# A change to a kernel

A Trainium2 kernel in Tile. Each change is traced through the code before it is run; then its result is given, and at the end why.

## The inputs

From the reference program:

~~~python
D_MODEL = 2048
BATCH = 1
SEQ = 256
DEPTH = 1
S5_WIDTH = D_MODEL // 2
S5_GROUP = 16
S5_GROUPS = S5_WIDTH // S5_GROUP
S5_STATE = 64
S5_DT_MIN = 0.001
S5_DT_MAX = 0.1
DN_HEADS = 8
DN_DK = 128
DN_DV = 128
DN_QK_WIDTH = DN_HEADS * DN_DK
DN_V_WIDTH = DN_HEADS * DN_DV
DN_CONV = 4
DN_CHUNK = 64
DN_DT_MIN = 0.001
DN_DT_MAX = 0.1
FFN_DIM = 5632
FFN_CONV = 3
NORM_EPS = 1e-6
OFF_U = S5_WIDTH
OFF_QKV = OFF_U + 2 * DN_QK_WIDTH + DN_V_WIDTH
OFF_Z = OFF_QKV + DN_V_WIDTH
OFF_BETA = OFF_Z + DN_HEADS
OFF_ALPHA = OFF_BETA + DN_HEADS
OFF_GS = OFF_ALPHA + D_MODEL
N_IN = OFF_GS + D_MODEL
SPLITS = [OFF_U, OFF_QKV, OFF_Z, OFF_BETA, OFF_ALPHA, OFF_GS]
D_MIX = D_MODEL
D_POOL = D_MIX // 2
POOL_WINDOWS = (2, 4, 8, 16)
N_POOL_GROUPS = len(POOL_WINDOWS)
POOL_GROUP_DIM = D_POOL // N_POOL_GROUPS
D_GLA = D_MIX - D_POOL
GLA_HEADS = 4
GLA_DV = D_GLA // GLA_HEADS
GLA_DK_TOTAL = D_GLA // 2
GLA_DK = GLA_DK_TOTAL // GLA_HEADS
GLA_GATE_RANK = 16
CHUNK = 64
D_FF = 5632
def setup_inputs(seed=0):
    out = dict(first_inputs(seed))
    for name, value in second_inputs(seed + 1).items():
        if name != "x":
            out[name + "_2"] = value
    return out
def setup_inputs(seed=0):
    import zlib
    import numpy as np
    out = dict(_drawn_inputs(seed))
    spreads = {}
    factors = {'mix_norm_w': 3.553,
     's5_log_dt': 32.184,
     's5_a_re': 64.0,
     's5_a_im': 32.008,
     's5_b_re': 44.0,
     's5_b_im': 46.04,
     's5_c_re': 44.688,
     's5_c_im': 45.016,
     'dn_norm_w': 7.213,
     'ffn_norm_w': 3.218,
     'ffn1_norm_2': 3.116,
     'b_alpha_2': 8.0,
     'gla_norm_2': 22.491,
     'ffn2_norm_2': 8.0,
     'final_norm_2': 8.491,
     'pool_scale_2': 3.169}
    for name, (base, spread) in spreads.items():
        noise = np.random.default_rng([zlib.crc32(name.encode()), seed]).standard_normal(out[name].shape)
        drawn = base * np.exp(spread * noise) if base else spread * noise
        out[name] = __import__('jax').numpy.asarray(drawn.astype(out[name].dtype))
    for name, factor in factors.items():
        out[name] = (out[name] * factor).astype(out[name].dtype)
    return out
~~~

## The kernel

This version passes the check below. Parts that the changes do not touch are left out, as marked.

~~~python
import math
from contextlib import ExitStack
import numpy as np
import concourse.bass as bass
import concourse.tile as tile
from concourse import mybir
from concourse._compat import with_exitstack
F32 = mybir.dt.float32
F32R = mybir.dt.float32r
I32 = mybir.dt.int32
AF = mybir.ActivationFunctionType
ALU = mybir.AluOpType
PSUM = bass.MemoryType.PSUM
P = 128
T = 256
D = 2048
KT = D // P
EPS = 1e-6
HEADS = 8
FT = 44
NS = 32
PC = {}
# ... lines 23 to 31 left out
NPC = _n
CC = {}
# ... lines 34 to 37 left out
NCC = _n
NC1 = P
@with_exitstack
def tile_kernel(ctx: ExitStack, tc: tile.TileContext, A, out, cfg=None):
    nc = tc.nc
    act, dve, pe, pool_e, sp = nc.scalar, nc.vector, nc.tensor, nc.gpsimd, nc.sync
    cfg = cfg or {}
    stop = cfg.get("stop")
    const = ctx.enter_context(tc.tile_pool(name="const", bufs=1))
    wp = ctx.enter_context(tc.tile_pool(name="wp", bufs=3))
    hp = ctx.enter_context(tc.tile_pool(name="hp", bufs=2))
    xp = ctx.enter_context(tc.tile_pool(name="xp", bufs=1))
    ev = ctx.enter_context(tc.tile_pool(name="ev", bufs=2))
    pg = ctx.enter_context(tc.tile_pool(name="pg", bufs=4, space=PSUM))
    px = ctx.enter_context(tc.tile_pool(name="px", bufs=4, space=PSUM))
    def bank():
        return px.tile([P, 512], F32, tag="side", name="side")
    def v3(ap, b):
        return ap.rearrange("p (a b) -> p a b", b=b)
    prm = const.tile([P, NPC], F32, name="prm")
    def quarter(q, name, keep=None):
        t = xp.tile([P, 4, T], F32, tag=f"x{q}", name=f"{name}{q}")
        if keep is not None:
            keep.append(t)
        return [t[:, i, :] for i in range(4)]
    def load_w(src, n=1024):
        raw = wp.tile([P, n], F32, tag="wr", bufs=cfg.get("wr", 4), name="wr")
        sp.dma_start(out=raw, in_=src)
        return raw
    x0, xq0 = [], []
    for q in range(4):
        t = xp.tile([P, 4, T], F32, tag=f"x{q}", name=f"x{q}")
# ... lines 70 to 72 left out
        if q == 0:
            sp.dma_start(out=prm, in_=A["prm"])
            raw0 = [load_w(A["w_u"][i]) for i in range(2)]
    def par(name, i=0, n=1):
        o, _ = PC[name]
        return prm[:, o + i : o + i + n]
    ones_mean = const.tile([P, P], F32, name="ones_mean")
    pool_e.memset(ones_mean, 1.0 / D)
    ones = const.tile([P, P], F32, name="ones")
    pool_e.memset(ones, 1.0)
    epst = const.tile([P, 2], F32, name="epst")
    pool_e.memset(epst[:, 0:1], EPS)
    pool_e.memset(epst[:, 1:2], EPS * EPS * P)
    warm = const.tile([P, 2], F32, name="warm")
    def warm_sqrt():
        act.activation(warm, epst, AF.Sqrt)
    warm_sqrt()
    ident = const.tile([P, P], F32, name="ident")
    sp.dma_start(out=ident, in_=A["ident"])
    def split_w(src, n=1024):
        raw = load_w(src, n)
        hi = wp.tile([P, n], F32R, tag="wh", bufs=cfg.get("wh", 3), name="wh")
        lo = wp.tile([P, n], F32R, tag="wl", bufs=cfg.get("wl", 3), name="wl")
        with tc.high_priority(offset=cfg.get("hpo", 600)):
            act.copy(out=hi, in_=raw)
            dve.tensor_tensor(out=lo, in0=raw, in1=hi.bitcast(F32), op=ALU.subtract)
        return hi, lo
    def split_x(dst, src):
        act.copy(out=dst[:, 0, :], in_=src)
        dve.tensor_tensor(out=dst[:, 1, :], in0=src, in1=dst[:, 0, :].bitcast(F32), op=ALU.subtract)
    def mm3(ps, wh, wl, xt, first, last):
        pe.matmul(ps, wl, xt[:, 0, :], start=first, stop=False)
        pe.matmul(ps, wh, xt[:, 1, :], start=False, stop=False)
        pe.matmul(ps, wh, xt[:, 0, :], start=False, stop=last)
    slices = [0]
    def gemm(srcs, xts):
        ps = pg.tile([P, T], F32, tag="pt", name="pt")
        n = len(xts)
        k = 0
        for s in srcs:
            hi, lo = split_w(s)
            h3, l3 = v3(hi, P), v3(lo, P)
            for j in range(8):
                mm3(ps, h3[:, j, :], l3[:, j, :], xts[k], k == 0, k == n - 1)
                k += 1
                if slices[0] and k % 4 == 0:
                    pump(slices[0] / 4 * 16 / 16)
        return ps
    def gemm2(srcs, xts):
        ps = pg.tile([P, 2, T], F32, tag="pt", name="pt2")
# ... lines 123 to 133 left out
    def low_half(ps, scale=1.0):
        t = ev.tile([P, T], F32, tag="e0", bufs=3, name="lowh")
        act.activation(t, ps[:, 1, :], AF.Copy, scale=scale)
        return t
    def join(o, ps):
        add(o, ps[:, 0, :], low_half(ps))
    def gemm_f32(raws, xs):
        ps = pg.tile([P, T], F32, tag="pt", name="pt")
        for i, raw in enumerate(raws):
            r3 = v3(raw, P)
            for j in range(8):
                k = 8 * i + j
                pe.matmul(ps, r3[:, j, :], xs[k], start=k == 0, stop=k == len(xs) - 1)
        return ps
    def rsqrt(r, s, t):
        act.activation(r, s, AF.Sqrt)
        dve.reciprocal(out=r, in_=r)
        mul(t, s, r)
        mul(t, t, r)
        ts(t, t, -0.5, ALU.mult, 1.5, ALU.add)
        mul(r, r, t)
    def rstd_of(acc, pre=None, ps=None):
# ... lines 156 to 158 left out
        r = ev.tile([P, T], F32, tag="rstd", bufs=2, name="rstd")
        a = ev.tile([P, T], F32, tag="e0", bufs=3, name="ra")
        b = ev.tile([P, T], F32, tag="e1", bufs=3, name="rb")
# ... lines 162 to 169 left out
    def square(k, xk, acc):
        if k == 0:
            act.activation(acc, xk, AF.Square)
        else:
            sq = ev.tile([P, T], F32, tag="sq", name="sq")
            act.activation(sq, xk, AF.Square)
            dve.tensor_tensor(out=acc, in0=acc, in1=sq, op=ALU.add)
    def rstd_tok(acc, pre=None, sb=True):
# ... lines 178 to 180 left out
        c = ev2.tile([P, 4, 2], F32, tag="rc", bufs=2, name="rc")
# ... lines 182 to 192 left out
        rd = ev2.tile([P, 2, P], F32, tag="rdg", bufs=1, name="rdg")
# ... lines 194 to 199 left out
        b = ev.tile([P, T], F32, tag="rstd", bufs=2, name="rstd")
        act.copy(out=b, in_=pb[:, :T])
        return b, r
    class Norm:
        def __init__(self):
            self.acc = None
        def add(self, k, xk):
            if k == 0:
                self.acc = new_acc()
            square(k, xk, self.acc)
            if k == KT - 2:
                act.activation(warm, self.acc[:, 0:2], AF.Sqrt)
        def rstd(self):
            return rstd_tok(self.acc)[0]
    def norm_block(k, xk, gain):
        g = par(gain, k)
        h = hp.tile([P, 2, T], F32R, tag=f"h{k}", name=f"h{k}")
        act.activation(h[:, 0, :], xk, AF.Copy, scale=g)
        dve.scalar_tensor_tensor(out=h[:, 1, :], in0=xk, scalar=g, in1=h[:, 0, :].bitcast(F32),
                                 op0=ALU.mult, op1=ALU.subtract)
        return h
    def new_acc():
        return ev2.tile([P, T], F32, tag="acc", bufs=2, name="acc")
    def scratch(i, shape, name):
        return hp.tile(shape, F32, tag=f"h{8 + i}", name=name)
    lanes = [[], []]
    side = lanes[0]
    credit = [0.0]
    def pump(n):
        credit[0] += n
        while credit[0] >= 1.0:
            credit[0] -= 1.0
            for lane in lanes:
                while lane:
                    try:
                        next(lane[0])
                        break
                    except StopIteration:
                        lane.pop(0)
    def drain():
        while any(lanes):
            pump(1)
    def mul(o, a, b):
        dve.tensor_tensor(out=o, in0=a, in1=b, op=ALU.mult)
    def add(o, a, b):
        dve.tensor_tensor(out=o, in0=a, in1=b, op=ALU.add)
    def sub(o, a, b):
        dve.tensor_tensor(out=o, in0=a, in1=b, op=ALU.subtract)
    def ts(o, a, s1, op0, s2=None, op1=None):
        if op1 is None:
            dve.tensor_scalar(out=o, in0=a, scalar1=s1, scalar2=None, op0=op0)
        else:
            dve.tensor_scalar(out=o, in0=a, scalar1=s1, scalar2=s2, op0=op0, op1=op1)
    def stt(o, a, s, b, op0, op1):
        dve.scalar_tensor_tensor(out=o, in0=a, scalar=s, in1=b, op0=op0, op1=op1)
    MAGIC = 12582912.0
# ... lines 256 to 275 left out
    def log1p_exp_negabs(o, src, tmp):
        e, z, z2 = o, tmp(), tmp()
        act.activation(e, src, AF.Abs)
        act.activation(e, e, AF.Exp, scale=-1.0)
        ts(z, e, 2.0, ALU.add)
        dve.reciprocal(out=z, in_=z)
        mul(z, z, e)
        mul(z2, z, z)
        ts(o, z2, 2.0 / 17.0, ALU.mult)
        for k in range(7, 0, -1):
            stt(o, o, 2.0 / (2 * k + 1), z2, ALU.add, ALU.mult)
        stt(o, o, 2.0, z, ALU.add, ALU.mult)
    def wsrc(name, b, n=2):
        return [A[name][n * b + i] for i in range(n)]
    mctx = ExitStack()
    mp = mctx.enter_context(tc.tile_pool(name="mp", bufs=1))
# ... lines 292 to 294 left out
    for q in range(4):
        sq = [hp.tile([P, 2, T], F32, tag=f"h{2 * q + i}", name="sq0") for i in range(2)]
# ... lines 297 to 303 left out
    u = mp.tile([P, 8, T], F32, tag="g0", name="u")
# ... lines 305 to 310 left out
    for k in range(KT):
        h = hp.tile([P, 2, T], F32R, tag=f"h{k}", name=f"h{k}")
# ... lines 313 to 315 left out
    def gemm_u():
        for b in range(nu, 8):
            ps = gemm(wsrc("w_u", b), hs)
            act.copy(out=u[:, b, :], in_=ps)
    ys = [None] * 8
    def put_ys(kt):
        y = hp.tile([P, 2, T], F32R, tag=f"h{kt if kt < 4 else kt + 4}", name=f"ys{kt}")
        split_x(y, u[:, kt, :])
        ys[kt] = y
    cst = mctx.enter_context(tc.tile_pool(name="cst", bufs=1))
    cs_t = [cst.tile([P, NC1], F32, name="cs_t")]
    sp.dma_start(out=cs_t[0], in_=A["cst"][:, :NC1])
    def con(name, i=0, n=P):
        o = CC[name][0] + i * P
        return cs_t[0][:, o : o + n] if o < NC1 else cs_t[1][:, o - NC1 : o - NC1 + n]
    ea = cst.tile([P, 8], F32, name="ea")
    s5ctx = ExitStack()
    sp_ = s5ctx.enter_context(tc.tile_pool(name="s5", bufs=2))
    def s5():
# ... lines 335 to 337 left out
        def tmp(dt=F32, w=NS):
            i = cnt[0]
            cnt[0] += 1
            t = pts[i // 12][:, cw * (i % 12) : cw * (i % 12) + w]
            return t if dt is F32 else t.bitcast(dt)
        lr, li = par("s5_re", 0, NS), par("s5_im", 0, NS)
        dts = tmp(w=40)
        ldt = tmp(w=40)
        dve.tensor_copy(out=ldt[:, :NS], in_=par("log_dt", 0, NS))
        dve.tensor_copy(out=ldt[:, NS:], in_=par("a_log", 0, 8))
        exp_acc(dts, ldt, lambda dt=F32: tmp(dt, 40))
        dve.tensor_copy(out=ea, in_=dts[:, NS:])
        dt = dts[:, :NS]
        mag = cst.tile([P, NS], F32, name="mag")
        z = tmp()
        mul(z, lr, dt)
        exp_acc(mag, z, tmp)
        yield
        th, n, r, q2, odd, r2, s, c = (tmp() for _ in range(8))
        mul(th, li, dt)
# ... lines 358 to 393 left out
        mul(co, co, q2)
        yield
        nr, ni, den, kr, ki = th, n, r, tmp(), tmp()
        mul(nr, mag, co)
# ... lines 398 to 411 left out
        pw = cst.tile([P, 3, 8, NS], F32, name="pw")
        def unit(l, cc, ss):
            mul(t1, cc, cc)
            mul(t2, ss, ss)
            add(t1, t1, t2)
            ts(t1, t1, -0.5, ALU.mult, 1.5, ALU.add)
            mul(pw[:, 0, l, :], cc, t1)
            mul(pw[:, 1, l, :], ss, t1)
            ts(pw[:, 2, l, :], pw[:, 1, l, :], -1.0, ALU.mult)
        unit(0, co, so)
        for l in range(1, 8):
# ... lines 423 to 428 left out
            unit(l, co, so)
        yield
        cc_ = mp.tile([P, NS, 2, 32], F32, tag="z", name="cmat")
        sp.dma_start(out=cc_, in_=A["s5_c"])
        w = mp.tile([P, 2, NS, 32], F32, tag="g1", name="wsm")
# ... lines 434 to 444 left out
        stt(cc_[:, :, 1, :], ta, -1.0, tb, ALU.mult, ALU.subtract)
        yield
        wr, wi = w[:, 0], w[:, 1]
        dve.memset(wr[:, :, 0:1], 1.0)
        dve.memset(wi[:, :, 0:1], 0.0)
        for l in range(5):
# ... lines 451 to 459 left out
            add(wi[:, :, n_ : 2 * n_], ta, tb)
        yield
        for kt in range(8):
            xa = [scratch(j, [P, 2, T], "xa") for j in range(4)]
            xb = [scratch(4 + j, [P, 2, T], "xb") for j in range(4)]
            for j in range(4):
                s_ = 4 * kt + j
                bm = sp_.tile([P, 2, P], F32, tag="bm", bufs=2, name="bm")
                sp.dma_start(out=bm, in_=A["s5_b"][s_])
                pb = bank()
                p2 = v3(pb, T)
                for c in range(2):
                    pe.matmul(p2[:, c, :], bm[:, c, :], u[:, kt, :], start=True, stop=True)
                wt = sp_.tile([P, 2, T], F32, tag="wt", name="wt")
                act.copy(out=wt[:, :, 0:32], in_=w[:, :, s_, :])
                for l in range(5, 8):
                    n_ = 1 << l
                    tm = sp_.tile([P, 2, P], F32, tag="tm", name="tm")
                    cc1, ss1, ns1 = (pw[:, i, l, s_ : s_ + 1] for i in range(3))
                    act.activation(tm[:, 0, :n_], wt[:, 0, :n_], AF.Copy, scale=cc1)
                    act.activation(tm[:, 1, :n_], wt[:, 0, :n_], AF.Copy, scale=ss1)
                    stt(wt[:, 0, n_ : 2 * n_], wt[:, 1, :n_], ns1, tm[:, 0, :n_], ALU.mult, ALU.add)
                    stt(wt[:, 1, n_ : 2 * n_], wt[:, 1, :n_], cc1, tm[:, 1, :n_], ALU.mult, ALU.add)
                yield
                wre = wt[:, 0, :].unsqueeze(1).to_broadcast([P, 2, T])
                wim = wt[:, 1, :].unsqueeze(1).to_broadcast([P, 2, T])
                t1, t2 = (hp.tile([P, 2, T], F32, tag=f"h{i}", name="t12") for i in (3 * (j % 2), 1))
# ... lines 487 to 489 left out
                sub(t1[:, 1, :], t1[:, 1, :], t2[:, 0, :])
                yield
                zz = hp.tile([P, 2, T], F32, tag="h2", name="zz")
                mb = mag[:, s_ : s_ + 1].to_broadcast([P, T])
# ... lines 494 to 497 left out
                mul(xb[j], zz, wim)
                yield
            yp = bank()
            cre, cim = cc_[:, 4 * kt : 4 * kt + 4, 0, :], cc_[:, 4 * kt : 4 * kt + 4, 1, :]
            cneg = sp_.tile([P, 4, 32], F32, tag="cneg", bufs=1, name="cneg")
            act.activation(cneg, cre, AF.Copy, scale=-1.0)
            for i, (cm, xx) in enumerate(((cre, [t[:, 0, :] for t in xa]), (cneg, [t[:, 1, :] for t in xb]),
                                          (cim, [t[:, 1, :] for t in xa]), (cim, [t[:, 0, :] for t in xb]))):
                for j in range(4):
                    pe.matmul(yp[32 * j : 32 * j + 32, :T], cm[:, j, :], xx[j],
                              start=i == 0, stop=i == 3, tile_position=(0, 32 * j))
            y = u[:, kt, :]
            stt(y, y, par("s5_d", kt), yp[:, :T], ALU.mult, ALU.add)
            act.activation(y, y, AF.Gelu)
            yield
    side.append(s5())
    pump(cfg.get("pre", 5))
    gemm_u()
    if stop == "s5":
        drain()
        o = ev.tile([P, 8, T], F32, tag="dbg", bufs=1, name="dbg")
# ... lines 519 to 525 left out
    def conv(ps, rstd, taps, n, dst):
        e = ps
        if rstd is not None:
            e = cpool[0].tile([P, T], F32, tag="e3", bufs=2, name="ce")
            join(e, ps)
            mul(e, e, rstd)
        act.activation(dst, e, AF.Copy, scale=taps(n - 1))
        for i in range(1, n):
            stt(dst[:, i:], e[:, : T - i], taps(n - 1 - i), dst[:, i:], ALU.mult, ALU.add)
    rate, rate2 = cfg.get("rate", 2), cfg.get("rate2", 4)
    qk, vv = [], []
    man = ExitStack()
    for hd in range(HEADS):
        if hd == cfg.get('m0', 1):
            man.enter_context(tc.manual_schedule(engines={mybir.EngineType.PE}))
        t = mp.tile([P, 2, T], F32, tag=f"qk{hd}", name=f"qk{hd}")
        v = mp.tile([P, T], F32, tag=f"v{hd}", name=f"v{hd}")
        for part, dst in ((0, t[:, 1, :]), (1, t[:, 0, :]), (2, v)):
            b = 3 * hd + part
            if b == cfg.get("dly", 4):
                slices[0] = rate
            if b % cfg.get("nat", 100) == cfg.get("nat", 100) - 1:
                ps = gemm_f32([load_w(s) for s in wsrc("w_qkv", b)], x0)
            else:
                ps = gemm(wsrc("w_qkv", b), hs)
            act.copy(out=dst, in_=ps)
        qk.append(t)
        vv.append(v)
    raw = wp.tile([P, KT * 16], F32, tag="wr", bufs=cfg.get("wr", 4), name="wba")
    sp.dma_start(out=raw, in_=A["w_ba"])
    bh = wp.tile([P, KT * 16], F32R, tag="wh", bufs=cfg.get("wh", 3), name="wbah")
    bl = wp.tile([P, KT * 16], F32R, tag="wl", bufs=cfg.get("wl", 3), name="wbal")
    act.copy(out=bh, in_=raw)
    sub(bl, raw, bh.bitcast(F32))
    ps = pg.tile([P, T], F32, tag="pt", name="pt")
    for k in range(KT):
        mm3(ps[:16, :], v3(bh, 16)[:, k, :], v3(bl, 16)[:, k, :], hs[k], k == 0, k == KT - 1)
    ba = cst.tile([16, T], F32, name="ba")
    act.copy(out=ba, in_=ps[:16, :])
    beta = cst.tile([P, 2, 8], F32, name="beta")
    gc = cst.tile([P, 2, 8], F32, name="gc")
    ngc = cst.tile([P, 2, 8], F32, name="ngc")
    negc = cst.tile([P, 2, 8], F32, name="negc")
    etl = cst.tile([P, 8], F32, name="etl")
    def dn_gates():
        pt = bank()
        p3 = v3(pt[:, :32], 16)
        for t in range(2):
            pe.transpose(p3[:, t, :], ba[:, P * t : P * t + P], ident[:16, :16])
        sm = cst.tile([P, 6, 2, 8], F32, name="sm")
        act.activation(beta, p3[:, :, 0:8], AF.Sigmoid)
        xa, g = sm[:, 0], sm[:, 1]
        add(xa, p3[:, :, 8:16], par("dt_bias", 0, 8).unsqueeze(1).to_broadcast([P, 2, 8]))
        cnt = [2]
        def tmp():
            cnt[0] += 1
            return sm[:, cnt[0] - 1].rearrange("p a b -> p (a b)")
        x2, g2 = (a.rearrange("p a b -> p (a b)") for a in (xa, g))
        log1p_exp_negabs(g2, x2, tmp)
        stt(g2, x2, 0.0, g2, ALU.max, ALU.add)
        stt(g, g, -1.0, ea.unsqueeze(1).to_broadcast([P, 2, 8]), ALU.mult, ALU.mult)
        yield
        pc = bank()
        pe.matmul(pc[:, :16], con("utri"), g2, start=True, stop=True)
        pe.matmul(pc[:, 16:24], ones, g[:, 0, :], start=True, stop=True)
        f = lambda a: a.rearrange("p a b -> p (a b)")
        dve.tensor_copy(out=f(gc), in_=pc[:, :16])
        ts(f(ngc), f(gc), -1.0, ALU.mult)
        act.activation(f(negc), f(gc), AF.Exp)
        ts(f(negc), f(negc), -1.0, ALU.mult)
        sub(etl, pc[:, 16:24], gc[:, 0, :])
        act.activation(etl, etl, AF.Exp)
        yield
    br = []
    for m in range(KT):
        ps = gemm(wsrc("w_gs", m), hs)
        if m % 4 == 0:
            br += quarter(m // 4, "br")
        t = br[m]
        act.activation(t, ps, AF.Sigmoid)
    zt = mp.tile([P, 8, T], F32, tag="zt", name="zt")
    for m in range(8):
        ps = gemm(wsrc("w_z", m), hs)
        act.activation(zt[:, m, :], ps, AF.Silu)
    gts = [hp.tile([P, 2, T], F32, tag=f"h{4 + i}", name=f"gd{i}") for i in range(4)]
    gts = [t[:, i, :] for t in gts for i in range(2)]
    def gate(m, t):
        ps = gemm(wsrc("w_gd", m), hs)
        act.activation(t, ps, AF.Sigmoid)
    for m in range(8):
        if m == 7:
            drain()
            for kt in range(8):
                put_ys(kt)
        gate(m, gts[m])
    s5ctx.close()
    dctx = ExitStack()
    dp = dctx.enter_context(tc.tile_pool(name="dn", bufs=1))
    cs_t.append(dp.tile([P, NCC - NC1], F32, name="cs_d"))
    sp.dma_start(out=cs_t[1], in_=A["cst"][:, NC1:])
    dsc2 = mp.tile([P, 2048], F32, tag="z", name="dsc2")
    ydn = [None] * HEADS
    mean_v = cst.tile([P, P], F32, name="mean_v")
    pool_e.memset(mean_v, 1.0 / P)
    eps_q = cst.tile([P, P], F32, name="eps_q")
    pool_e.memset(eps_q, EPS * P)
    def bc4(a):
        return a.unsqueeze(1).to_broadcast([P, 4, P])
    def dn_pair(h0):
        ch = h0 // 2 % 2
        for h in range(h0, h0 + 2):
            for part, t in ((0, qk[h][:, 1, :]), (1, qk[h][:, 0, :]), (2, vv[h])):
                b = 3 * h + part
                c = ev.tile([P, T], F32, tag="e1", bufs=3, name="cc")
                conv(t, None, lambda i: par("dn_conv", 4 * b + i), 4, c)
                act.activation(t, c, AF.Silu)
            yield
        dtd, nt, x, xt, at = (v3(a, P) if a is not None else scratch(4 + ch, [P, 4, P], "dsc4")
                                 for a in dsl[4 * ch : 4 * ch + 4] + [None])
        qg = dp.tile([P, 2, P], F32, tag="qg", bufs=2, name="qg")
        ssk = dp.tile([P, 8, 4], F32, tag="ssk", bufs=2, name="ssk")
        for hh in range(2):
            h = h0 + hh
            gd = dp.tile([P, 2, P], F32, tag="gd", bufs=1, name="gd")
            for t in range(2):
                act.activation(gd[:, t, :], ident, AF.Copy, scale=gc[:, t, h : h + 1])
            gp = bank()
            g3 = v3(gp[:, :T], P)
            pe.matmul(gp[:, :T], ones, gd.rearrange("p a b -> p (a b)"), start=True, stop=True)
            for t in range(2):
                stt(dtd[:, 2 * hh + t, :], g3[:, t, :], ngc[:, t, h : h + 1], con("lowmask"), ALU.add, ALU.add)
            act.activation(qg[:, hh, :], g3[:, 1, :], AF.Exp)
            mul(qg[:, hh, :], qg[:, hh, :], qk[h][:, 1, P:])
        act.activation(dtd, dtd, AF.Exp)
        yield
        kqs = []
        for hh in range(2):
            h = h0 + hh
            kq = bank()
            kq4 = kq.rearrange("p (t c i) -> p t c i", t=2, c=2)
            kqs.append(kq4)
            for t in range(2):
                pe.matmul(kq4[:, t], qk[h][:, 0, P * t : P * t + P], qk[h][:, :, P * t : P * t + P],
                          start=True, stop=True)
                gj = dp.tile([P, P], F32, tag="junk", bufs=1, name="junk")
                dve.scalar_tensor_tensor(out=gj, in0=kq4[:, t, 0, :], scalar=1.0, in1=ident,
                                         op0=ALU.mult, op1=ALU.mult,
                                         accum_out=ssk[:, 0, 2 * hh + t : 2 * hh + t + 1])
        s_, nk, rk, rk2, brk, brk2, etk, tm = (ssk[:, i, :] for i in range(8))
        ts(s_, s_, EPS, ALU.add)
        act.activation(nk, s_, AF.Sqrt)
        dve.reciprocal(out=rk, in_=nk)
        mul(rk, rk, s_)
# ... lines 679 to 681 left out
        dve.reciprocal(out=rk2, in_=s_)
        for hh in range(2):
            sl = slice(2 * hh, 2 * hh + 2)
            mul(brk[:, sl], rk[:, sl], beta[:, :, h0 + hh])
            mul(brk2[:, sl], rk2[:, sl], beta[:, :, h0 + hh])
            mul(etk[:, 2 * hh : 2 * hh + 1], rk[:, 2 * hh : 2 * hh + 1], etl[:, h0 + hh : h0 + hh + 1])
        for hh in range(2):
            for t in range(2):
                q = 2 * hh + t
                stt(nt[:, q, :], kqs[hh][:, t, 0, :], brk2[:, q : q + 1], dtd[:, q, :], ALU.mult, ALU.mult)
                stt(at[:, q, :], kqs[hh][:, t, 1, :], rk[:, q : q + 1], dtd[:, q, :], ALU.mult, ALU.mult)
        yield
        pt = bank()
        p4 = v3(pt, P)
        for q in range(4):
            pe.transpose(p4[:, q, :], nt[:, q, :], ident)
        stt(x, p4, -1.0, bc4(con("lev0")), ALU.mult, ALU.mult)
        add(x, x, bc4(ident))
        stt(xt, nt, -1.0, bc4(con("levt", 0)), ALU.mult, ALU.mult)
        add(xt, xt, bc4(ident))
        n = nt
        act.copy(out=n, in_=p4)
        yield
        for l in range(1, 7):
            pa = v3(bank(), P)
            for q in range(4):
                pe.matmul(pa[:, q, :], n[:, q, :], xt[:, q, :], start=True, stop=True)
            p1 = dtd
            mul(p1, pa, bc4(con("levt", l)))
            if l > 1:
                pc = v3(bank(), P)
                for q in range(4):
                    pe.transpose(pc[:, q, :], xt[:, q, :], ident)
                act.copy(out=x, in_=pc)
            yield
            pb = v3(bank(), P)
            for q in range(4):
                pe.matmul(pb[:, q, :], x[:, q, :], p1[:, q, :], start=True, stop=True)
            sub(xt, xt, pb)
            yield
        for hh in range(2):
            h = h0 + hh
            pv = bank()
            pv3 = v3(pv, P)
            for t in range(2):
                pe.transpose(pv3[:, t, :], vv[h][:, P * t : P * t + P], ident)
            pe.transpose(pv3[:, 2, :], qk[h][:, 0, :P], ident)
            vt = v3(dsc2[:, 1024 + 512 * ch : 1408 + 512 * ch], P)
            q = 2 * hh
            for t in range(2):
                act.activation(vt[:, t, :], pv3[:, t, :], AF.Copy, scale=nk[:, q + t : q + t + 1])
            act.activation(vt[:, 2, :], pv3[:, 2, :], AF.Copy, scale=etk[:, q : q + 1])
            yield
            pu = bank()
            pu3 = v3(pu, P)
            st = x if hh == 0 else dtd
            vn0, s1, v1, vn1 = (st[:, i, :] for i in range(4))
            pe.matmul(pu3[:, 0, :], xt[:, q, :], vt[:, 0, :], start=True, stop=True)
            act.activation(vn0, pu3[:, 0, :], AF.Copy, scale=brk[:, q : q + 1])
            pe.matmul(pu3[:, 1, :], vt[:, 2, :], vn0, start=True, stop=True)
            act.copy(out=s1, in_=pu3[:, 1, :])
            yield
            pe.matmul(pu3[:, 2, :], qk[h][:, 0, P:], s1, start=True, stop=True)
            stt(v1, pu3[:, 2, :], negc[:, 1, h : h + 1], vt[:, 1, :], ALU.mult, ALU.add)
            pe.matmul(pu3[:, 3, :], xt[:, q + 1, :], v1, start=True, stop=True)
            act.activation(vn1, pu3[:, 3, :], AF.Copy, scale=brk[:, q + 1 : q + 2])
            yield
            po = bank()
            pe.matmul(po[:, :P], vn0, at[:, q, :], start=True, stop=True)
            pe.matmul(po[:, P:T], s1, qg[:, hh, :], start=True, stop=False)
            pe.matmul(po[:, P:T], vn1, at[:, q + 1, :], start=False, stop=True)
            sq = v3(dsc2[:, 512 * ch : 512 * ch + 512], T)
            act.activation(sq[:, 0, :], po[:, :T], AF.Square)
            act.activation(sq[:, 1, :], qk[h][:, 1, :], AF.Square)
            pr = bank()
            pe.matmul(pr[:, :T], eps_q, sq[:, 1, :], start=True, stop=False)
            pe.matmul(pr[:, :T], mean_v, sq[:, 0, :], start=False, stop=True)
            r = dp.tile([P, T], F32, tag="rd", bufs=2, name="rd")
            act.activation(r, pr[:, :T], AF.Sqrt, bias=epst[:, 1:2])
            dve.reciprocal(out=r, in_=r)
            mul(r, r, po[:, :T])
            stt(zt[:, h, :], r, par("dn_norm"), zt[:, h, :], ALU.mult, ALU.mult)
            y = mp.tile([P, 2, T], F32R, tag=f"qk{h}", name=f"ydn{h}")
            split_x(y, zt[:, h, :])
            ydn[h] = y
            yield
    dsc = [mp.tile([P, 4, 512], F32, tag=f"g{i}", name=f"dsc{i}") for i in range(2)]
    dsl = [d[:, i, :] for d in dsc for i in range(4)]
    slices[0] = rate2
    side.append(dn_gates())
    pump(2)
    for h0 in range(0, HEADS, 2):
        lanes[h0 // 2 % 2].append(dn_pair(h0))
    for m in range(KT):
        pa = gemm(wsrc("w_glu", 2 * m, 1), ys[:8])
        pb = gemm(wsrc("w_glu", 2 * m + 1, 1), ys[:8])
        t = ev.tile([P, T], F32, tag="e0", bufs=3, name="glu")
        act.activation(t, pb, AF.Sigmoid)
        mul(t, pa, t)
        mul(br[m], br[m], t)
    g2 = [hp.tile([P, 2, T], F32, tag=f"h{i}", name=f"ge{i}") for i in range(4)]
    gts += [t[:, i, :] for t in g2 for i in range(2)]
    for m in range(8, KT):
        gate(m, gts[m])
    drain()
    slices[0] = 0
    man.close()
    mg = []
    for m in range(KT):
        gm = gts[m]
        ps = gemm(wsrc("w_dn", m, 1), ydn)
        t = ev.tile([P, T], F32, tag="e0", bufs=3, name="mg")
        mul(t, ps, gm)
        add(t, t, br[m])
        y = hp.tile([P, 2, T], F32R, tag=f"h{m}", name=f"mg{m}")
        split_x(y, t)
        mg.append(y)
    dctx.close()
    mctx.close()
    ev2 = ctx.enter_context(tc.tile_pool(name="ev2", bufs=2))
# ... lines 802 to 804 left out
    for m in range(KT):
        if m % 4 == 0:
            xi4 = ev2.tile([P, 4, T], F32, tag="xin", bufs=1, name="xin")
# ... lines 808 to 819 left out
    def ffn(up, down, hs, rstd, conv_w, scale, fin):
        with tc.tile_pool(name="hid", bufs=2) as hd:
            cpool[0] = hd
            late = [rstd]
            def up_group(c):
                tiles = []
                for i in range(max(8 * c - 4, 0), 8 * c + 4):
                    a = ev.tile([P, T], F32, tag="e1", bufs=3, name="fa")
                    b = ev2.tile([P, T], F32, tag="e2", bufs=2, name="fb")
# ... lines 829 to 832 left out
                    for j, t in ((0, a), (1, b)):
# ... lines 834 to 837 left out
                        else:
                            conv(ps, rstd, lambda q: par(conv_w, 3 * (2 * i + j) + q), 3, t)
                        if j == 0:
                            act.activation(a, a, AF.Silu)
                    mul(a, a, b)
                    y = hd.tile([P, 2, T], F32R, tag=f"hid{i % 8}", name=f"hid{i}")
                    split_x(y, a)
                    tiles.append(y)
                    pump(1)
                return tiles
            def put(m, ps, last):
                if scale is None:
                    lo = low_half(ps)
                    add(xs_[m], ps[:, 0, :], xs_[m])
                else:
                    lo = low_half(ps, scale)
                    stt(xs_[m], ps[:, 0, :], scale, xs_[m], ALU.mult, ALU.add)
                add(xs_[m], xs_[m], lo)
                if last:
                    fin(m)
            def down_group(c, tiles):
                if len(tiles) == 8:
                    for m in range(KT):
                        put(m, gemm2([A[down][KT * (c - 1) + 8 + m]], tiles), c == 5)
                    return
                for m2 in range(KT // 2):
                    hi, lo = split_w(A[down][m2])
                    h3, l3 = v3(hi, P), v3(lo, P)
                    for j in range(2):
                        ps = gemm2([(h3[:, 4 * j : 4 * j + 4, :], l3[:, 4 * j : 4 * j + 4, :])], tiles)
                        put(2 * m2 + j, ps, False)
            prev = up_group(0)
            for c in range(1, 6):
# ... lines 871 to 877 left out
    def fin1(m):
        n1.add(m, xs_[m])
        act.activation(xs_[m], xs_[m], AF.Copy, scale=par("final_norm", m))
        h2[m] = norm_block(m, xs_[m], "ffn1_norm")
        n2.add(m, xs_[m])
    ffn("f_up", "f_down", hs, nrm.rstd, "ffn_conv", None, fin1)
    hs = h2
    def late1():
        r1, c1 = rstd_tok(n1.acc)
        r2, _ = rstd_tok(n2.acc, pre=c1)
        def scale_x():
            for k in range(KT):
                mul(xs_[k], xs_[k], r1)
                if k % 4 == 3:
                    yield
        side.append(scale_x())
        return r2
    if stop == "block1":
# ... lines 896 to 900 left out
    def fin2(m):
        h3[m] = norm_block(m, xs_[m], "mix_norm_2")
        n3.add(m, xs_[m])
# ... lines 904 to 910 left out
    gp_ = m2.enter_context(tc.tile_pool(name="gla", bufs=1))
    cst2 = gp_.tile([P, NC2], F32, name="cst2")
    sp.dma_start(out=cst2, in_=A["cst2"])
    wal = gp_.tile([16, 4, P], F32, name="wal")
    sp.dma_start(out=wal, in_=A["w_alpha"])
    wpl = gp_.tile([P, 4, 2, T], F32, name="wpl")
# ... lines 917 to 921 left out
    mean_g = gp_.tile([P, P], F32, name="mean_g")
    pool_e.memset(mean_g, 1.0 / 256.0)
    raw = wp.tile([P, KT * 16], F32, tag="wr", bufs=cfg.get("wr", 4), name="wgr")
    sp.dma_start(out=raw, in_=A["w_r"])
    bh = wp.tile([P, KT * 16], F32R, tag="wh", bufs=cfg.get("wh", 3), name="wgrh")
    bl = wp.tile([P, KT * 16], F32R, tag="wl", bufs=cfg.get("wl", 3), name="wgrl")
    act.copy(out=bh, in_=raw)
    sub(bl, raw, bh.bitcast(F32))
    ps = pg.tile([P, T], F32, tag="pt", name="pt")
    for k in range(KT):
        mm3(ps[:16, :], v3(bh, 16)[:, k, :], v3(bl, 16)[:, k, :], hs[k], k == 0, k == KT - 1)
    rm = n3.rstd()
    gr = gp_.tile([16, T], F32, name="gr")
    mul(gr, ps[:16, :], rm[:16, :])
    sg = gp_.tile([P, 8, T], F32, name="sg")
    ymix = [None] * KT
    def gla_head(hd, q, k, vts):
        lg = [scratch(i, [P, 2, T], "lg") for i in range(2)]
        xl, la = lg[0][:, 0, :], lg[0][:, 1, :]
        pa = bank()
        pe.matmul(pa[:, :T], wal[:, hd, :], gr, start=True, stop=True)
        ts(xl, pa[:, :T], par("b_alpha", hd), ALU.add)
        cnt = [-1]
        def tmp():
            cnt[0] += 1
            return lg[1][:, cnt[0], :]
        log1p_exp_negabs(la, xl, tmp)
        stt(la, xl, 0.0, la, ALU.min, ALU.subtract)
        yield
        ex = [scratch(2 + i, [P, 2, T], "ex") for i in range(2)]
        qd, ki, kt, bc = ex[0][:, 0, :], ex[0][:, 1, :], ex[1][:, 0, :], ex[1][:, 1, :]
        dve.tensor_tensor_scan(out=bc, data0=reset, data1=la, initial=0.0, op0=ALU.mult, op1=ALU.add)
        bl_ = gp_.tile([P, 8], F32, tag="bl", bufs=2, name="bl")
        ts(bl_[:, 0:4], v3(bc, 64)[:, :, 63], 0.0625, ALU.mult)
        act.activation(bl_[:, 4:8], bl_[:, 0:4], AF.Exp)
        act.activation(qd, bc, AF.Exp, scale=0.0625)
        act.activation(ki, bc, AF.Exp, scale=-0.0625)
        for c in range(4):
            act.activation(kt[:, 64 * c : 64 * c + 64], bc[:, 64 * c : 64 * c + 64], AF.Exp, scale=-0.0625,
                           bias=bl_[:, c : c + 1])
        mul(qd, qd, q)
        mul(ki, ki, k)
        mul(kt, kt, k)
        qp = gp_.tile([P, 3, P], F32, tag="qp", bufs=2, name="qp")
        pool_e.memset(qp, 0.0)
        for c in range(1, 4):
            o = 64 * (c % 2)
            act.copy(out=qp[:, c - 1, o : o + 64], in_=qd[:, 64 * c : 64 * c + 64])
        yield
        pb = bank()
        for t in range(2):
            pe.transpose(pb[:, P * t : P * t + P], kt[:, P * t : P * t + P], ident)
        ktt = gp_.tile([P, 3, P], F32, tag="ktt", bufs=2, name="ktt")
        for c in range(3):
            t = c // 2
            act.activation(ktt[:, c, :], pb[:, P * t : P * t + P], AF.Copy, scale=half[:, c % 2 : c % 2 + 1])
        pv = v3(bank(), T)
        for t in range(2):
            for f in range(2):
                pe.transpose(pv[:, t, P * f : P * f + P], vts[f][:, P * t : P * t + P], ident)
        vt = scratch(4, [P, 2, T], "vtg")
        act.copy(out=vt, in_=pv)
        yield
        pc = v3(bank()[:, :T], P)
        for t in range(2):
            pe.matmul(pc[:, t, :], ki[:, P * t : P * t + P], qd[:, P * t : P * t + P], start=True, stop=True)
        sc = gp_.tile([P, 2, P], F32, tag="sc", bufs=2, name="sc")
        pool_e.memset(sc, 0.0)
        for t in range(2):
            dve.copy_predicated(sc[:, t, :], low64, pc[:, t, :])
        st = gp_.tile([P, 3, T], F32, tag="st", bufs=1, name="st")
        for c in range(3):
            pk = bank()
            pe.matmul(pk[:, :T], ktt[:, c, :], vt[:, c // 2, :], start=True, stop=True)
            if c == 0:
                act.copy(out=st[:, 0, :], in_=pk[:, :T])
            else:
                stt(st[:, c, :], st[:, c - 1, :], bl_[:, 4 + c : 5 + c], pk[:, :T], ALU.mult, ALU.add)
        yield
        po = bank()
        po3 = v3(po, T)
        for f in range(2):
            fs = slice(P * f, P * f + P)
            pe.matmul(po3[:, f, 0:P], vt[:, 0, fs], sc[:, 0, :], start=True, stop=False)
            pe.matmul(po3[:, f, 0:P], st[:, 0, fs], qp[:, 0, :], start=False, stop=True)
            pe.matmul(po3[:, f, P:T], vt[:, 1, fs], sc[:, 1, :], start=True, stop=False)
            pe.matmul(po3[:, f, P:T], st[:, 1, fs], qp[:, 1, :], start=False, stop=False)
            pe.matmul(po3[:, f, P:T], st[:, 2, fs], qp[:, 2, :], start=False, stop=True)
        sq = scratch(5, [P, 2, T], "sqg")
        act.activation(sq, po3, AF.Square)
        pr = bank()
        for f in range(2):
            pe.matmul(pr[:, :T], mean_g, sq[:, f, :], start=f == 0, stop=f == 1)
        r = gp_.tile([P, T], F32, tag="rg", bufs=2, name="rg")
        act.activation(r, pr[:, :T], AF.Sqrt, bias=epst[:, 0:1])
        dve.reciprocal(out=r, in_=r)
        for f in range(2):
            mul(vts[f], po3[:, f, :], r)
        yield
    gv = []
    for hd in range(4):
        hq = gp_.tile([P, T], F32, name=f"gq{hd}")
        hk = gp_.tile([P, T], F32, name=f"gk{hd}")
        hv = [gp_.tile([P, T], F32, name=f"gv{hd}_{f}") for f in range(2)]
        for j, t in enumerate((hq, hk, *hv)):
            ps = gemm(wsrc("w_gla", 4 * hd + j), hs)
            if j == 0:
                stt(t, ps, P ** -0.5, rm, ALU.mult, ALU.mult)
            else:
                mul(t, ps, rm)
            pump(1)
        gv += hv
        side.append(gla_head(hd, hq, hk, hv))
    def pool_group(g, up):
        w = 1 << g
        cur = up
        for i in range(g + 1):
            n = 1 << i
            nx = gp_.tile([P, 2, 16 + T], F32, tag="pw", bufs=2, name="pw")
# ... lines 1041 to 1043 left out
        pl = gp_.tile([P, 2, T], F32, tag="pl", bufs=1, name="pl")
        mul(pl, cur[:, :, 16:], v3(rcnt, T)[:, g, :].unsqueeze(1).to_broadcast([P, 2, T]))
        sub(pl, pl, up[:, :, 16:])
        pp = v3(bank(), T)
        for d in range(2):
            for c in range(2):
                pe.matmul(pp[:, d, :], wpl[:, g, c, P * d : P * d + P], pl[:, c, :], start=c == 0, stop=c == 1)
            y = hp.tile([P, 2, T], F32R, tag=f"h{2 * g + d}", name=f"yp{g}_{d}")
            s_ = par("pool_scale", 2 * g + d)
            act.activation(y[:, 0, :], pp[:, d, :], AF.Copy, scale=s_)
            stt(y[:, 1, :], pp[:, d, :], s_, y[:, 0, :].bitcast(F32), ALU.mult, ALU.subtract)
            ymix[2 * g + d] = y
    for g in range(4):
        up = gp_.tile([P, 2, 16 + T], F32, tag="up", bufs=2, name="up")
# ... lines 1058 to 1073 left out
    for m in range(8):
        y = hp.tile([P, 2, T], F32R, tag=f"h{8 + m}", name=f"yg{m}")
# ... lines 1076 to 1089 left out
    def fin3(m):
        n5.add(m, xs_[m])
        act.activation(xs_[m], xs_[m], AF.Copy, scale=par("final_norm_2", m))
    ffn("f2_up", "f2_down", hs, n4.rstd, None, 0.5, fin3)
    r, _ = rstd_tok(n5.acc, sb=False)
# ... lines 1095 to 1100 left out
def layout(i):
    f = {k: np.asarray(v) for k, v in i.items()}
    def kn(w):
        k, n = w.shape
        a = w.reshape(k // 1024, 8, P, n // P, P).transpose(3, 0, 2, 1, 4)
        return np.ascontiguousarray(a).reshape(-1, P, 1024)
    def vec(v):
        return v.reshape(-1, P).T
# ... lines 1109 to 1116 left out
    def blocks(w):
        return w.reshape(w.shape[0], -1, P).transpose(2, 1, 0)
    qkv = np.stack([np.arange(P) + P * (h + 8 * part) for h in range(HEADS) for part in range(3)]).reshape(-1)
    F = FT * P
    up = np.stack([np.arange(P) + P * b + F * half for b in range(FT) for half in range(2)]).reshape(-1)
    prm["dn_conv"] = blocks(f["dn_conv_w"][0][:, qkv]).reshape(P, -1)
    prm["ffn_conv"] = blocks(f["ffn_conv_w"][0][:, up]).reshape(P, -1)
    def st(a):
        return a.reshape(NS, 2, 64).transpose(1, 2, 0).reshape(P, NS)
    prm["s5_re"], prm["s5_im"] = st(f["s5_a_re"][0]), st(f["s5_a_im"][0])
# ... lines 1127 to 1144 left out
    def cols(w, *parts):
        return w[:, np.concatenate([np.arange(a, b) for a, b in parts])]
# ... lines 1147 to 1150 left out
    def narrow(a):
        return np.ascontiguousarray(a.reshape(KT, P, 16).transpose(1, 0, 2)).reshape(P, KT * 16)
# ... lines 1153 to 1159 left out
    def down(a):
        main = a[4 * P :].reshape(5, 8, P, KT, P).transpose(0, 3, 2, 1, 4).reshape(-1, P, 1024)
        head = a[: 4 * P].reshape(4, P, 8, 2, P).transpose(2, 1, 3, 0, 4).reshape(-1, P, 1024)
        return np.concatenate([head, main])
# ... lines 1164 to 1180 left out
def consts2():
    c = np.zeros((P, NC2), np.float32)
    i, j = np.arange(P)[:, None], np.arange(P)[None, :]
    c[:, 0:P] = ((i <= j) & (i // 64 == j // 64)).astype(np.int32).view(np.float32)
    t = np.arange(T)
    c[:, P : P + T] = t % 64 != 0
    for g in range(4):
        c[:, P + T + g * T : P + 2 * T + g * T] = 1.0 / np.minimum(t + 1, 2 << g)
    c[:, P + 5 * T] = np.arange(P) < 64
    c[:, P + 5 * T + 1] = np.arange(P) >= 64
    return c
# ... lines 1192 to 1194 left out
    def put(name, m, k=0):
        c[:, CC[name][0] + k * P : CC[name][0] + (k + 1) * P] = m
# ... lines 1197 to 1205 left out
def kernel(**inputs):
# ... lines 1207 to 1210 left out
    aps = {n[3:]: nc.dram_tensor(n, a.shape, mybir.dt.from_np(a.dtype), kind="ExternalInput").ap()
           for n, a in arrays.items()}
    out = nc.dram_tensor("out", (KT, P, T), F32, kind="ExternalOutput").ap()
# ... lines 1214 to 1219 left out
~~~

## The check

Each version is built for the chip and then run in the instruction-level simulator with its race detector on. The run must end, and the outputs must be finite and agree with the reference within bounds. A version can fail by a data race, a semaphore race, a deadlock, NaN or inf, wrong values, a read of memory that it has not written, or a refusal by the build. The simulator fills memory that was never written with NaN and refuses most reads of bytes that still belong to an earlier tile. Tile gives a tile its slot at its first write; tiles of one tag take their slots in the order in which the code first writes them, while other ready work may be reordered; a deadlock over slots is found when the kernel is built.

## Change 1, to the kernel above

~~~diff
--- before.py
+++ after.py
@@ -596,6 +596,16 @@
         sub(etl, pc[:, 16:24], gc[:, 0, :])
         act.activation(etl, etl, AF.Exp)
         yield
+    lanes[1].append(dn_gates())
+    def dn_conv(h0):
+        for h in range(h0, h0 + 2):
+            for part, t in ((0, qk[h][:, 1, :]), (1, qk[h][:, 0, :]), (2, vv[h])):
+                b = 3 * h + part
+                c = ev.tile([P, T], F32, tag="e1", bufs=3, name="cc")
+                conv(t, None, lambda i: par("dn_conv", 4 * b + i), 4, c)
+                act.activation(t, c, AF.Silu)
+                yield
+    lanes[1] += [dn_conv(0), dn_conv(2)]
     br = []
     for m in range(KT):
         ps = gemm(wsrc("w_gs", m), hs)
@@ -627,28 +637,26 @@
     ydn = [None] * HEADS
     mean_v = cst.tile([P, P], F32, name="mean_v")
     pool_e.memset(mean_v, 1.0 / P)
-    eps_q = cst.tile([P, P], F32, name="eps_q")
-    pool_e.memset(eps_q, EPS * P)
     def bc4(a):
         return a.unsqueeze(1).to_broadcast([P, 4, P])
     def dn_pair(h0):
         ch = h0 // 2 % 2
-        for h in range(h0, h0 + 2):
-            for part, t in ((0, qk[h][:, 1, :]), (1, qk[h][:, 0, :]), (2, vv[h])):
-                b = 3 * h + part
-                c = ev.tile([P, T], F32, tag="e1", bufs=3, name="cc")
-                conv(t, None, lambda i: par("dn_conv", 4 * b + i), 4, c)
-                act.activation(t, c, AF.Silu)
-            yield
+        if h0 >= 4:
+            yield from dn_conv(h0)
         dtd, nt, x, xt, at = (v3(a, P) if a is not None else scratch(4 + ch, [P, 4, P], "dsc4")
                                  for a in dsl[4 * ch : 4 * ch + 4] + [None])
         qg = dp.tile([P, 2, P], F32, tag="qg", bufs=2, name="qg")
         ssk = dp.tile([P, 8, 4], F32, tag="ssk", bufs=2, name="ssk")
+        gds = []
+        for hh in range(2):
+            gd = dp.tile([P, 2, P], F32, tag="gd", bufs=2, name="gd")
+            for t in range(2):
+                act.activation(gd[:, t, :], ident, AF.Copy, scale=gc[:, t, h0 + hh : h0 + hh + 1])
+            gds.append(gd)
+        yield
         for hh in range(2):
             h = h0 + hh
-            gd = dp.tile([P, 2, P], F32, tag="gd", bufs=1, name="gd")
-            for t in range(2):
-                act.activation(gd[:, t, :], ident, AF.Copy, scale=gc[:, t, h : h + 1])
+            gd = gds[hh]
             gp = bank()
             g3 = v3(gp[:, :T], P)
             pe.matmul(gp[:, :T], ones, gd.rearrange("p a b -> p (a b)"), start=True, stop=True)
@@ -719,43 +727,51 @@
                 pe.matmul(pb[:, q, :], x[:, q, :], p1[:, q, :], start=True, stop=True)
             sub(xt, xt, pb)
             yield
+        hd = []
         for hh in range(2):
             h = h0 + hh
-            pv = bank()
-            pv3 = v3(pv, P)
+            pv3 = v3(bank(), P)
             for t in range(2):
                 pe.transpose(pv3[:, t, :], vv[h][:, P * t : P * t + P], ident)
             pe.transpose(pv3[:, 2, :], qk[h][:, 0, :P], ident)
-            vt = v3(dsc2[:, 1024 + 512 * ch : 1408 + 512 * ch], P)
+            o = 512 * (2 * ch + hh)
+            vt = v3(dsc2[:, o : o + 384], P)
             q = 2 * hh
             for t in range(2):
                 act.activation(vt[:, t, :], pv3[:, t, :], AF.Copy, scale=nk[:, q + t : q + t + 1])
             act.activation(vt[:, 2, :], pv3[:, 2, :], AF.Copy, scale=etk[:, q : q + 1])
-            yield
-            pu = bank()
-            pu3 = v3(pu, P)
             st = x if hh == 0 else dtd
-            vn0, s1, v1, vn1 = (st[:, i, :] for i in range(4))
-            pe.matmul(pu3[:, 0, :], xt[:, q, :], vt[:, 0, :], start=True, stop=True)
-            act.activation(vn0, pu3[:, 0, :], AF.Copy, scale=brk[:, q : q + 1])
-            pe.matmul(pu3[:, 1, :], vt[:, 2, :], vn0, start=True, stop=True)
-            act.copy(out=s1, in_=pu3[:, 1, :])
-            yield
-            pe.matmul(pu3[:, 2, :], qk[h][:, 0, P:], s1, start=True, stop=True)
-            stt(v1, pu3[:, 2, :], negc[:, 1, h : h + 1], vt[:, 1, :], ALU.mult, ALU.add)
-            pe.matmul(pu3[:, 3, :], xt[:, q + 1, :], v1, start=True, stop=True)
-            act.activation(vn1, pu3[:, 3, :], AF.Copy, scale=brk[:, q + 1 : q + 2])
-            yield
-            po = bank()
+            hd.append((hh, h, q, vt, v3(dsc2[:, o : o + 512], T)) + tuple(st[:, i, :] for i in range(4)))
+        yield
+        pus = [v3(bank(), P) for _ in hd]
+        for (hh, h, q, vt, sq, vn0, s1, v1, vn1), pu in zip(hd, pus):
+            pe.matmul(pu[:, 0, :], xt[:, q, :], vt[:, 0, :], start=True, stop=True)
+            act.activation(vn0, pu[:, 0, :], AF.Copy, scale=brk[:, q : q + 1])
+        yield
+        for (hh, h, q, vt, sq, vn0, s1, v1, vn1), pu in zip(hd, pus):
+            pe.matmul(pu[:, 1, :], vt[:, 2, :], vn0, start=True, stop=True)
+            act.copy(out=s1, in_=pu[:, 1, :])
+        yield
+        for (hh, h, q, vt, sq, vn0, s1, v1, vn1), pu in zip(hd, pus):
+            pe.matmul(pu[:, 2, :], qk[h][:, 0, P:], s1, start=True, stop=True)
+            stt(v1, pu[:, 2, :], negc[:, 1, h : h + 1], vt[:, 1, :], ALU.mult, ALU.add)
+        yield
+        for (hh, h, q, vt, sq, vn0, s1, v1, vn1), pu in zip(hd, pus):
+            pe.matmul(pu[:, 3, :], xt[:, q + 1, :], v1, start=True, stop=True)
+            act.activation(vn1, pu[:, 3, :], AF.Copy, scale=brk[:, q + 1 : q + 2])
+        yield
+        pos = [bank() for _ in hd]
+        for (hh, h, q, vt, sq, vn0, s1, v1, vn1), po in zip(hd, pos):
             pe.matmul(po[:, :P], vn0, at[:, q, :], start=True, stop=True)
             pe.matmul(po[:, P:T], s1, qg[:, hh, :], start=True, stop=False)
             pe.matmul(po[:, P:T], vn1, at[:, q + 1, :], start=False, stop=True)
-            sq = v3(dsc2[:, 512 * ch : 512 * ch + 512], T)
             act.activation(sq[:, 0, :], po[:, :T], AF.Square)
-            act.activation(sq[:, 1, :], qk[h][:, 1, :], AF.Square)
+            act.activation(sq[:, 1, :], qk[h][:, 1, :], AF.Square, scale=P * EPS ** 0.5)
+            add(sq[:, 0, :], sq[:, 0, :], sq[:, 1, :])
+        yield
+        for (hh, h, q, vt, sq, vn0, s1, v1, vn1), po in zip(hd, pos):
             pr = bank()
-            pe.matmul(pr[:, :T], eps_q, sq[:, 1, :], start=True, stop=False)
-            pe.matmul(pr[:, :T], mean_v, sq[:, 0, :], start=False, stop=True)
+            pe.matmul(pr[:, :T], mean_v, sq[:, 0, :], start=True, stop=True)
             r = dp.tile([P, T], F32, tag="rd", bufs=2, name="rd")
             act.activation(r, pr[:, :T], AF.Sqrt, bias=epst[:, 1:2])
             dve.reciprocal(out=r, in_=r)
@@ -764,12 +780,10 @@
             y = mp.tile([P, 2, T], F32R, tag=f"qk{h}", name=f"ydn{h}")
             split_x(y, zt[:, h, :])
             ydn[h] = y
-            yield
+        yield
     dsc = [mp.tile([P, 4, 512], F32, tag=f"g{i}", name=f"dsc{i}") for i in range(2)]
     dsl = [d[:, i, :] for d in dsc for i in range(4)]
     slices[0] = rate2
-    side.append(dn_gates())
-    pump(2)
     for h0 in range(0, HEADS, 2):
         lanes[h0 // 2 % 2].append(dn_pair(h0))
     for m in range(KT):
~~~

### Trace

1. Hunks in order.
 - (a) `lanes[1].append(dn_gates())` moves up, ahead of the `br` loop. A new generator `dn_conv(h0)` (tag `e1`, six yields) is queued for heads 0-3.
 - (b) `eps_q` goes. `dn_pair` convolves only for `h0 >= 4`. Tag `gd` goes to bufs=2, with both tiles written before an added `yield`.
 - (c) The per-head tail becomes stages over both heads. `vt` and `sq` move in `dsc2`. `pus` and `pos` each hold two `side` banks, and `pr` stays one bank per head. The epsilon term becomes a scaled Square plus `add`.
 - (d) The final `yield` moves out of the head loop. The late `dn_gates` append and `pump(2)` go.

2. Early gates: are the inputs written? `ba` is filled by `act.copy(out=ba, in_=ps[:16, :])` before the append. `ea` is written before the first yield of `s5`, and `pump(cfg.get("pre", 5))` has already run that part. `ones` and `ident` come from the top of the kernel. For `con("utri")`, the table `CC` is left out. With offset 0 it reads `cs_t[0]`, loaded earlier; with an offset of at least `NC1` it would index `cs_t[1]` before that exists. The printed lines do not decide this, so no verdict rests on it.

3. Early convolution: `dn_conv(0)` reads `qk[0]`, `qk[1]`, `vv[0]` and `vv[1]`; `dn_conv(2)` reads heads 2 and 3. The `hd` loop has appended all eight by then. Each trip writes `c` (3 slots), and then `act.activation(t, c, AF.Silu)` writes back over `t`, which orders itself after the reads of `t` by `conv`. The lambda uses `b` within the same call, so late binding does no harm. `drain()` at `m == 7` empties both lanes before any `dn_pair` is queued, so heads 0-3 are convolved once, and heads 4-7 once by `yield from dn_conv(h0)`.

4. Does the new `gd` order change values? `gds[0]` and `gds[1]` use columns `h0` and `h0 + 1` of `gc`, which `dn_gates` filled before the drain. Two tiles against two slots, with the other lane sharing the tag: lane 0 writes two in one step, lane 1 wants two in the same step, and lane 0 reads its own two only in the next step. Both lanes' pairs write `gd` in their first step after any convolution. Lane 1's first `gd` write needs a slot freed by lane 0's `pe.matmul(gp[:, :T], ones, gd...)`, which the code places in the following trip.

5. Is step 4 a cycle by itself? Slot order for `gd` is A0, A1, B0, B1. The reader of A0 is lane 0's `gp` matmul, which needs A0 and a bank, not B0. ACT work is not under the manual schedule (`engines={mybir.EngineType.PE}`), so B0's write may be placed after that matmul. Lane 1's PE work that needs B0 also comes later in code order than lane 0's matmul. Between them PE has only the main `gemm` stream and lane 0's own work. This suspicion yields delay rather than a cycle.

6. `dsc2`: o = 512*(2*ch + hh) gives 0, 512, 1024, 1536, and the last `sq` ends at 2048, within the tile. `sq` overlies `vt` of the same head. `vt[:, 0]` is last read in the pu-0 stage, `vt[:, 2]` in pu-1 and `vt[:, 1]` in the `stt` of pu-2. `sq[:, 0, :]` is written two stages later. These are write-after-read cases on one tile, which the framework tracks. Head 0 keeps its state in `x` and head 1 in `dtd`. Both are free after the last `sub(xt, xt, pb)`, while `at`, a separate scratch, survives.

7. Arithmetic: the old term was EPS·P·Σq². The new one is (1/P)·Σ(P·√EPS·q)² = P·EPS·Σq². These are equal, and `mean_v` now carries both parts. The Square takes an immediate scale, which the Trainium skill's ScalarE page allows.

8. Banks: `px` has bufs=4, and every `bank()` uses tag `side`. How do the lanes step? `pump` advances each lane once per credit. After the drain, lane 0 holds pairs 0 and 4 and lane 1 holds pairs 2 and 6. Pairs 0 and 2 both skip the convolution and have equal yield counts, so the lanes run in lockstep, lane 0 first.

9. Transposes stage: `pv3` is read out within its step, so nothing is carried over. `pus` stage, first trip: lane 0 takes A0, A1 and lane 1 takes B0, B1. Four are live, held over three further yields. No other bank is requested in those steps, since `gemm` uses `pg`. Four fit in four.

10. `pos` stage, step k. Lane 0's `pus` had their last read in step k-1 (`act.activation(vn1, pu[:, 3, :], ...)`), so `poA0` and `poA1` take those two slots. Lane 1's `pus` likewise ended in step k-1, so `poB0` and `poB1` take the other two. All four slots are now `po` tiles. Then comes the new `yield`.

11. Step k+1, lane 0, first head: `pr = bank()` and `pe.matmul(pr[:, :T], mean_v, sq[:, 0, :], ...)` need a fifth bank. Which `po` can release?
 - `poA0` is still read by `mul(r, r, po[:, :T])`, whose `r` comes from this very `pr`.
 - `poA1` is read by the same line for the second head, behind its own, later `pr`.
 - `poB0` and `poB1` are read by lane 1's step k+1, each behind a `pr` first written after lane 0's.

 Every holder waits on the `pr` that waits for a holder.

12. Could reordering escape? `poB0` would have to be first written after lane 0's `pr`, but tiles of one tag are first written in code order, and PE is under `manual_schedule` until `man.close()`. Could one lane run ahead? Only unequal yields could do that, and there are none. In the old code `po` and `pr` were obtained and finished in a single step with no yield between, while the other lane held at most one `pu`.

13. Remaining space question: `gd` adds 1 KiB and `eps_q` removes 0.5 KiB per partition. The growth is small and the total cannot be formed.

14. Weighing: the new `yield` between the `pos` stage and the `pr` stage leaves four live `po` banks over two lockstep lanes, and a fifth bank is required to free any of them. This is certain on every schedule and is met while slots are assigned at build. The hidden `utri` offset stays undecided. The forecast is a slot deadlock on tag `side`.

Verdict before the run: it deadlocks (chance of passing: 4 in 100).

### Result

The version deadlocked.

~~~text
DeadlockException: Deadlock detected!
Tile gd_6857 (needed by I-6858, InstActivation from kernel.py::654) is waiting for a slot of tag 'gd' (without tag= or offset=, a tile's tag is its name) of pool 'dn' (bufs=2); all of that tag's slots are held by gd_6848, gd_6851.
Tile wh_6805 (needed by I-6807, InstTensorCopy from kernel.py::97) is waiting for a slot of tag 'wh' (without tag= or offset=, a tile's tag is its name) of pool 'wp' (bufs=3); all of that tag's slots are held by wh_6604, wh_6691, wh_6746.
Tile wr_7131 (needed by I-7132, InstDMACopy from kernel.py::65) is waiting for a slot of tag 'wr' (without tag= or offset=, a tile's tag is its name) of pool 'wp' (bufs=4); all of that tag's slots are held by wr_6803, wr_6864, wr_6997, wr_7060.
Tile side_6620 (needed by I-6621, InstMatmult from kernel.py::774) is waiting for a slot of tag 'side' (without tag= or offset=, a tile's tag is its name) of pool 'px' (bufs=4); all of that tag's slots are held by side_6573, side_6574, side_6587, side_6588.
If the tiles on a line above must be live at the same time, raise bufs= for their tag or give some of them another tag.
  line 1228, in kernel: with tile.TileContext(nc) as tc:
~~~

## Trying a fix

Step 11 found this fault. The waiting `side_6620` at line 774 is lane 0's first `pr`; its holders `side_6573`, `side_6574`, `side_6587`, `side_6588` are the two pairs of `po`. The `yield` after `add(sq...)` set it off. The `gd`, `wh` and `wr` lines follow from PE's stalled queue.

~~~diff
--- before.py
+++ after.py
@@ -769,5 +769,4 @@
             act.activation(sq[:, 1, :], qk[h][:, 1, :], AF.Square, scale=P * EPS ** 0.5)
             add(sq[:, 0, :], sq[:, 0, :], sq[:, 1, :])
-        yield
         for (hh, h, q, vt, sq, vn0, s1, v1, vn1), po in zip(hd, pos):
             pr = bank()
~~~

One lane now finishes both `po` and both `pr` before the other lane asks for its `po`. Lane 1's `pus` had their last reads one trip earlier, so at most four banks, in fact three, must be live there. No space is added. Pairs 0 and 2 already passed their `gd` writes, which leaves that tag a small risk, and tracing got past `con("utri")`. Values or races not reached before remain the main doubt. Chance of passing: 88 in 100.

The patched version passed the check.

The run confirms that removing one `yield` cures the slot cycle, with outputs in bounds and no race reported; the patched version was not run on a chip. The early gates, early convolutions and staged tail remain. The gap between the `po` and `pr` stages is given up, so no main `gemm` work is placed there in code order. No second printed place needs mending. The passing run tests the hunks only together.

## Why change 1 failed

The deciding rule is Tile's slot order: a tile that waits for a slot must have a holder whose last use does not depend on the waiting tile or on one first written after it. `bufs=4` and the stage lines supply the count. Before the change, each head requested `po` and `pr` and finished both inside one step, so the other lane could not add its own `po` in between.

On a chip. The build stops while the instructions are being ordered, so no program exists and nothing reaches a chip.

The trace in hindsight. Step 11 decided it; steps 8, 10 and 12 supply the lockstep, the count and the fixed slot order.

Step 2 left `con("utri")` open because `CC` is left out. The first message comes from scheduling at the exit of `TileContext`, after all tracing, so `cs_t[1]` was not indexed too early. Step 5 called `gd` a delay and not a cycle by itself; the patched version keeps its bufs=2 and its write order and passes, which supports that reading.

To carry over. When a change batches work of lockstep generator lanes and puts a `yield` between obtaining PSUM banks and their last read, multiply the banks held per lane by the lanes and add the next bank needed to release one. Compare that with the tag's bufs.
